# A change to a kernel

A Trainium2 kernel in Tile. Each change is traced through the code before it is run; then its result is given, and at the end why.

## The inputs

From the reference program:

~~~python
D_MODEL = 2048
BATCH = 1
SEQ = 256
DEPTH = 1
N_MIXERS = 3
N_HEADS = 16
HEAD_DIM = D_MODEL // N_HEADS
D_FF = 4 * D_MODEL
CONV_WIDTH = 31
MOBA_BLOCK = 256
MOBA_TOPK = 3
MOBA_Q_CHUNK = 16
FOX_Q_BLOCK = 128
NORM_EPS = 1e-6
NEG_INF = -1e30
LAYER_MIXERS = tuple(i % N_MIXERS for i in range(DEPTH))
N_CONV = LAYER_MIXERS.count(0)
N_MOBA = LAYER_MIXERS.count(1)
N_FOX = LAYER_MIXERS.count(2)
HEAD_DIM_2 = 128
N_HEADS_A = D_MODEL // 256
N_KV_A = max(1, N_HEADS_A // 4)
N_HEADS_B = D_MODEL // 256
GRID_W = 64
NA_ROWS = 8
NA_COLS = 16
Q_BLOCK = 128
ROPE_THETA = 10000.0
ROPE_AXIS_DIM = HEAD_DIM_2 // 2
D_FF_2 = -(-(8 * D_MODEL) // (3 * 256)) * 256
IN_SPLITS = (
    N_HEADS_A * HEAD_DIM_2,
    N_KV_A * HEAD_DIM_2,
    N_KV_A * HEAD_DIM_2,
    N_HEADS_B * HEAD_DIM_2,
    N_HEADS_B * HEAD_DIM_2,
    N_HEADS_B * HEAD_DIM_2,
    D_MODEL,
    D_MODEL,
)
D_IN = sum(IN_SPLITS)
_drawn_inputs = setup_inputs
def setup_inputs(seed=0):
    out = dict(first_inputs(seed))
    for name, value in second_inputs(seed + 1).items():
        if name != "x":
            out[name + "_2"] = value
    return out
def setup_inputs(seed=0):
    import zlib
    import numpy as np
    out = dict(_drawn_inputs(seed))
    spreads = {}
    factors = {'norm1_g': 4.596,
     'norm2_g': 3.33,
     'conv_b_in': 4.764,
     'conv_ln_g': 4.229,
     'conv_ln_b': 4.739,
     'conv_b_out': 2.927,
     'b_ada_2': 5.749,
     'norm1_w_2': 8.0,
     'q_norm_w_2': 8.0,
     'k_norm_w_2': 8.0,
     'nat_rpb_2': 51.242,
     'norm2_w_2': 6.909,
     'conv_dw_b': 3.667}
    for name, (base, spread) in spreads.items():
        noise = np.random.default_rng([zlib.crc32(name.encode()), seed]).standard_normal(out[name].shape)
        drawn = base * np.exp(spread * noise) if base else spread * noise
        out[name] = jnp.asarray(drawn.astype(out[name].dtype))
    for name, factor in factors.items():
        out[name] = (out[name] * factor).astype(out[name].dtype)
    return out
~~~

## The kernel

This version passes the check below. Parts that the changes do not touch are left out, as marked.

~~~python
import math
from contextlib import ExitStack, contextmanager
import numpy as np
import concourse.bass as bass
import concourse.tile as tile
from concourse import mybir
F32 = mybir.dt.float32
F32R = mybir.dt.float32r
AF = mybir.ActivationFunctionType
ALU = mybir.AluOpType
AX = mybir.AxisListType
P = 128
D = 2048
KB = D // P
S = 256
HD = 128
GRID_W = 64
NA_ROWS = 8
NA_COLS = 16
CONV_W = 31
D_FF = 8192
D_FF2 = 5632
EPS = 1e-6
SCALE = HD ** -0.5
FF_GROUPS = (16, 14, 14)
AHEAD = 1
CONV_PACE = 1.1
LN_STEPS = 6
WOUT_PACE = 1.2
MLP_PACE = 0.64
MERGE_PACE = 1.5
FFN_PACE = 0.18
QKV_PACE = 0.3
EARLY = 6
SLICES = 8
NATIVE = (8, 11, 14)
PE_CONV = (4, 10, 14, 15)
POOL_CONV = (1, 3, 5, 7, 9, 12)
NPROD = 8
NU = 7
PAD = 4
TAPS = 8
POOL_TAPS = 8
LAG = 2
RING = 6
QKV_ORDER = [8, 9, 10, 11, *range(8)] + [b + i for i in range(8) for b in (12, 20, 28)]
_VEC = [
    ("c", 16), ("c_2", 16), ("norm1_g", 16), ("norm2_g", 16), ("mod_b", 96),
    ("conv_b_in", 32), ("conv_dw_b", 16), ("conv_ln_g", 16), ("conv_ln_b", 16),
    ("conv_b_out", 16), ("norm1_w_2", 16), ("norm2_w_2", 16), ("b_ada_2", 96),
    ("final_w_2", 16), ("q_norm_w_2", 1), ("k_norm_w_2", 1), ("conv_dw_w", 16 * CONV_W),
    ("conv_pe_w", 32 * len(PE_CONV)),
]
VOFF = {}
# ... lines 55 to 58 left out
NVEC = _o
C_ID, C_COS, C_SIN, C_ROT, C_FLIP, C_MASK, C_REP, NCONST = 0, 128, 384, 640, 768, 896, 960, 992
class Builder:
    def __init__(self, ctx, tc, a):
        self.tc, self.nc, self.a = tc, tc.nc, a
        pool = lambda n, b, **k: ctx.enter_context(tc.tile_pool(name=n, bufs=b, **k))
        self.big = pool("big", 1)
        self.wp = pool("wp", 4)
        self.sp = pool("sp", 4)
        self.tp = pool("tp", 8)
        self.ps = pool("ps", 5, space=bass.MemoryType.PSUM)
        self.n = 0
        self.jobs = []
        self.rate = self.due = 0.0
        self.stages = []
        self.between = None
        self.plan, self.ahead = self.weights(), []
    @contextmanager
    def in_order(self):
        block = self.nc.cur_bb.bb.instructions
        n = len(block)
        yield
        last = {}
        for i in block[n:]:
            if i.engine in last:
                self.tc.add_manual_dep(
                    i, last[i.engine],
                    mybir.DependencyInfo(mybir.DependencyClass.NoSync, mybir.DependencyReason.DATA),
                    reason="in_order")
            last[i.engine] = i.name
    def nm(self, s):
        self.n += 1
        return f"{s}_{self.n}"
    def t1(self, w=S):
        return self.tp.tile([P, w], F32, tag="t1", name=self.nm("t1"))
    def t2(self):
        return self.tp.tile([P, 2, S], F32, tag="t2", bufs=2, name=self.nm("t2"))
    def small(self, w=16):
        return self.tp.tile([P, w], F32, tag="sm", bufs=4, name=self.nm("sm"))
    def keep(self, shape, name):
        return self.big.tile(shape, F32, tag=name, name=name)
    def mmps(self):
        return self.ps.tile([P, 2 * S], F32, tag="mm", name=self.nm("mm"))
    def aux(self):
        return self.ps.tile([P, 2 * S], F32, tag="aux", bufs=3, name=self.nm("aux"))
    def vec(self, name, i=0, n=1):
        o = VOFF[name] + i
        return self.vecs[:, o:o + n]
    def split(self, hi, lo, src):
        self.nc.scalar.copy(hi, src)
        self.nc.vector.tensor_tensor(out=lo, in0=src, in1=hi, op=ALU.subtract)
    def weights(self):
        a = self.a
        out = []
        for j in range(EARLY, 16):
            out += [(a["conv_in"][16 + j], 16, j not in NATIVE), (a["conv_in"][j], 16)]
        out += [(a["conv_out"][j], 16) for j in range(16)]
        for g in range(4):
            out += [(a["w1"][g * 16 + j], 16) for j in range(16)]
            out += [(a["w2"][j][:, g * D:(g + 1) * D], 16) for j in range(16)]
        out += [(a["win"][b], 16) for b in QKV_ORDER]
        out += [(a["win"][b], 16) for b in (36, 52)]
        for j in range(16):
            if j < 15:
                out += [(a["win"][b + j + 1], 16) for b in (36, 52)]
            out.append((a["oab"][j], 16))
        out += [(a["wout"][j], 16) for j in range(16)]
        f0 = 0
        for n in FF_GROUPS:
            out += [((a["wg"] if j % 2 == 0 else a["wu"])[f0 + j // 2], 16) for j in range(2 * n)]
            out += [(a["wd"][j][:, f0 * P:(f0 + n) * P], n) for j in range(16)]
            f0 += n
        return out
    def take(self):
        while self.plan and len(self.ahead) <= AHEAD:
            self.ahead.append(self.load_w(*self.plan.pop(0)))
        return self.ahead.pop(0)
    def load_w(self, src, nk=16, parted=True):
        w = self.wp.tile([P, nk, P], F32, tag="wf", name=self.nm("wf"))
        self.nc.sync.dma_start(out=w, in_=src.rearrange("p (k c) -> p k c", c=P))
        if not parted:
            return w
        parts = []
        for k0 in range(0, nk, 8):
            n = min(8, nk - k0)
            wh = self.sp.tile([P, n, P], F32R, tag="wh", name=self.nm("wh"))
            wl = self.sp.tile([P, n, P], F32R, tag="wl", name=self.nm("wl"))
            self.nc.scalar.copy(wh, w[:, k0:k0 + n, :])
            if self.between:
                self.between()
            self.nc.vector.tensor_tensor(out=wl, in0=w[:, k0:k0 + n, :], in1=wh, op=ALU.subtract)
            parts.append((wh, wl))
        return parts
    def mm(self, ps, w, k, x, first, last):
        wh, wl = w[k // 8]
        h, l = wh[:, k % 8, :], wl[:, k % 8, :]
        for i, (a, b) in enumerate(((h, 0), (h, 1), (l, 0))):
            self.nc.tensor.matmul(ps, lhsT=a, rhs=x[:, b], start=(first and i == 0), stop=(last and i == 2))
    def mm_group(self, ws, x, ks, xs=None):
        xs = xs or ks
        pss = [self.mmps()[:, :S] for _ in ws]
        for i, (k, kx) in enumerate(zip(ks, xs)):
            for ps, w in zip(pss, ws):
                self.mm(ps, w, k, x[:, kx], i == 0, i == len(ks) - 1)
        return pss
    def linear(self, n, x, nk, evict, step=None, lead=3):
        j = 0
        while j < n:
            g = lead if j == 0 else 1
            g = min(g, n - j)
            ws = [self.take() for i in range(g)]
            pss = self.mm_group(ws, x, list(range(nk)))
            for i in range(g):
                evict(j + i, pss[i])
                if step:
                    step()
            j += g
    def mod_part(self, src, part, cvec, bias, out):
        nc = self.nc
        H = D // 2
        red = self.small()
        for half in range(2):
            acc = self.wp.tile([P, H], F32, tag="acc", bufs=1, name=self.nm("acc"))
            c0 = part * D + half * H
            for k in range(0, KB, 2):
                w = self.wp.tile([P, 2, H], F32, tag="wf", name=self.nm("wm"))
                nc.sync.dma_start(out=w, in_=src[k * P:(k + 2) * P, c0:c0 + H].rearrange("(k p) c -> p k c", p=P))
                for i in range(2):
                    if k + i == 0:
                        nc.vector.tensor_scalar_mul(acc, w[:, 0], cvec[:, 0:1])
                    else:
                        nc.vector.scalar_tensor_tensor(out=acc, in0=w[:, i], scalar=cvec[:, k + i:k + i + 1], in1=acc,
                                                       op0=ALU.mult, op1=ALU.add)
                yield
            for g in range(2):
                tr = self.aux()
                for j in range(4):
                    nc.tensor.transpose(tr[:, j * P:(j + 1) * P], acc[:, (4 * g + j) * P:(4 * g + j + 1) * P],
                                        self.ident)
                nc.vector.tensor_reduce(out=red[:, 8 * half + 4 * g:8 * half + 4 * g + 4],
                                        in_=tr.rearrange("p (j k) -> p j k", k=P), op=ALU.add, axis=AX.X)
        nc.vector.tensor_add(out=out, in0=red, in1=bias)
        yield
    def mod_part_pe(self, src, part, cpad, bias, out):
        nc = self.nc
        row = self.aux()
        for k in range(KB):
            w = self.wp.tile([P, D], F32, tag="wf", name=self.nm("wm"))
            nc.sync.dma_start(out=w, in_=src[k * P:(k + 1) * P, part * D:(part + 1) * D])
            for j in range(4):
                nc.tensor.matmul(row[32 * j:32 * j + 32, :], lhsT=cpad[:, k], rhs=w[:, j * 512:(j + 1) * 512],
                                 start=(k == 0), stop=(k == KB - 1), skip_group_check=True)
            yield
        rows = self.t2().rearrange("p a t -> p (a t)")
        nc.scalar.copy(rows, row)
        tr = self.aux()
        for b in range(4):
            nc.tensor.transpose(tr[:, b * P:(b + 1) * P], rows[:, b * P:(b + 1) * P], self.ident)
        nc.vector.tensor_tensor(out=out.rearrange("p (j b) -> p j b", j=4),
                                in0=tr.rearrange("p (b j c) -> p j b c", b=4, j=4)[:, :, :, 0],
                                in1=bias.rearrange("p (j b) -> p j b", j=4), op=ALU.add)
        yield
    def run(self, gen):
        for _ in gen:
            pass
    def pace(self, rate, wait=0):
        self.rate, self.due = rate, -wait * rate
    def step(self, n=None):
        self.due += self.rate if n is None else n
        while self.due >= 1 and self.jobs:
            self.due -= 1
            while self.jobs:
                try:
                    next(self.jobs[0])
                    break
                except StopIteration:
                    self.jobs.pop(0)
        if not self.jobs:
            self.due = 0.0
    def flush(self):
        while self.jobs:
            self.step(1)
    def advance(self):
        for g in list(self.stages):
            try:
                next(g)
            except StopIteration:
                self.stages.remove(g)
    def rstd(self, ps, out=None):
        nc = self.nc
        v, y, t = self.t1(), self.t1(), self.t1()
        nc.scalar.activation(y, ps, AF.Abs_reciprocal_sqrt, bias=self.eps)
        nc.vector.tensor_scalar_add(v, ps, EPS)
        nc.vector.tensor_tensor(out=t, in0=y, in1=y, op=ALU.mult)
        nc.vector.scalar_tensor_tensor(out=t, in0=t, scalar=-0.5, in1=v, op0=ALU.mult, op1=ALU.mult)
        r = self.t1() if out is None else out
        nc.vector.scalar_tensor_tensor(out=r, in0=t, scalar=1.5, in1=y, op0=ALU.add, op1=ALU.mult)
        return r
    def warm_rsqrt(self, src):
        d = self.small(1)
        self.nc.scalar.activation(d, src, AF.Abs_reciprocal_sqrt, scale=0.0, bias=self.eps)
    def square_sum(self, ps, src, j):
        nc = self.nc
        if j == 0:
            self.sqs = self.tp.tile([P, S], F32, tag="sqs", bufs=1, name=self.nm("sqs"))
            nc.scalar.activation(self.sqs, src, AF.Square)
            return
        sq = self.t1()
        nc.scalar.activation(sq, src, AF.Square)
        if j < KB - 1:
            nc.vector.tensor_tensor(out=self.sqs, in0=self.sqs, in1=sq, op=ALU.add)
        if j == KB - 2:
            nc.tensor.matmul(ps, lhsT=self.ones_d, rhs=self.sqs, start=True, stop=False)
        if j == KB - 1:
            nc.tensor.matmul(ps, lhsT=self.ones_d, rhs=sq, start=False, stop=True)
    def sq_into(self, ps, src, first, last, ones=None):
        sq = self.t1()
        self.nc.scalar.activation(sq, src, AF.Square)
        self.nc.tensor.matmul(ps, lhsT=self.ones_d if ones is None else ones, rhs=sq, start=first, stop=last)
    def norm_to(self, dst, ps, a, b):
        nc = self.nc
        r = self.rstd(ps)
        for kb in range(KB):
            h = self.t1()
            nc.vector.scalar_tensor_tensor(out=h, in0=self.x[:, kb], scalar=a[:, kb:kb + 1], in1=r,
                                           op0=ALU.mult, op1=ALU.mult)
            nc.scalar.activation(dst[:, kb, 0], h, AF.Identity, bias=b[:, kb:kb + 1])
            nc.vector.scalar_tensor_tensor(out=dst[:, kb, 1], in0=h, scalar=b[:, kb:kb + 1], in1=dst[:, kb, 0],
                                           op0=ALU.add, op1=ALU.subtract)
    def gain(self, name, sc, g):
        t = self.keep([P, 16], name)
        self.nc.vector.scalar_tensor_tensor(out=t, in0=sc, scalar=1.0, in1=g, op0=ALU.add, op1=ALU.mult)
        return t
    def actHL(self, tag):
        t = self.big.tile([P, KB * 2 * S + 64], F32R, tag=tag, name=self.nm(tag))
        return t[:, 4:4 + KB * 2 * S].rearrange("p (k a t) -> p k a t", a=2, t=S)
    def head_norm_rope(self, q, w):
        nc = self.nc
        ps = self.aux()
        self.sq_into(ps[:, :S], q, True, True, ones=self.ones_h)
        r = self.rstd(ps[:, :S])
        nc.vector.scalar_tensor_tensor(out=q, in0=q, scalar=w, in1=r, op0=ALU.mult, op1=ALU.mult)
        yield
        yield
        rot = self.aux()
        nc.tensor.matmul(rot[:, :S], lhsT=self.rot, rhs=q, start=True, stop=True)
        ta, tb = self.t1(), self.t1()
        nc.vector.tensor_tensor(out=ta, in0=q, in1=self.cos, op=ALU.mult)
        nc.vector.tensor_tensor(out=tb, in0=rot[:, :S], in1=self.sin, op=ALU.mult)
        nc.vector.tensor_tensor(out=q, in0=ta, in1=tb, op=ALU.add)
    def tokens_first(self, v, out):
        nc = self.nc
        tr = self.aux()
        for kb in range(2):
            nc.tensor.transpose(tr[:, kb * P:(kb + 1) * P], v[:, kb * P:(kb + 1) * P], self.ident)
        nc.scalar.copy(out, tr[:, :S])
    def attend(self, q, k, v, dst, bias=None):
        nc = self.nc
        sc = self.aux()
        for b in range(2):
            nc.tensor.matmul(sc[:, b * S:(b + 1) * S], lhsT=q[:, b * P:(b + 1) * P], rhs=k,
                             start=(b == 0), stop=(b == 1), skip_group_check=True)
        p = self.t2()
        m, l = self.small(2), self.small(2)
        if bias is None:
            src = sc.rearrange("p (b k) -> p b k", b=2)
            scale = SCALE
        else:
            src = p
            scale = 1.0
            for b in range(2):
                nc.vector.scalar_tensor_tensor(out=p[:, b], in0=sc[:, b * S:(b + 1) * S], scalar=SCALE, in1=bias[b],
                                               op0=ALU.mult, op1=ALU.add)
        nc.vector.tensor_reduce(out=m, in_=src, op=ALU.max, axis=AX.X)
        nc.vector.tensor_scalar_mul(m, m, -scale)
        for b in range(2):
# ... lines 335 to 342 left out
        for kb in range(2):
# ... lines 344 to 349 left out
        for kb in range(2):
            nc.tensor.matmul(o[:, :S], lhsT=v[:, kb * P:(kb + 1) * P], rhs=pt[:, kb], start=(kb == 0), stop=(kb == 1))
        self.split(dst[:, 0], dst[:, 1], o[:, :S])
    def build(self):
# ... lines 354 to 369 left out
        self.eps = self.keep([P, 1], "eps")
        nc.vector.memset(self.eps, EPS)
        self.ones_h = self.keep([P, P], "ones_h")
# ... lines 373 to 376 left out
        mod = lambda b, i: mods[:, b * 96 + i * 16:b * 96 + (i + 1) * 16]
# ... lines 378 to 384 left out
        def mod_job_pe(i):
            return self.mod_part_pe(a["mod_w"], i - 2, cpad, self.vec("mod_b", i * 16, 16), mod(0, i))
        def mod_job(b, i):
            return self.mod_part(a["mod_w"] if b == 0 else a["w_ada"], i if b else i - 2, sc[:, b * 16:(b + 1) * 16],
                                 self.vec("mod_b" if b == 0 else "b_ada_2", i * 16, 16), mod(b, i))
        SH1, SC1, G1, SH2, SC2, G2 = range(6)
        front = self.big.tile([P, 2 * KB * S], F32, tag="uHL", name="front")
# ... lines 392 to 394 left out
        slots = self.big.tile([P, 4, D], F32, tag="m", name="slots")
        ring = [slots[:, n] for n in range(4)]
        ring += [front[:, KB * S + n * D:KB * S + (n + 1) * D] for n in range(RING - 4)]
        KS = KB // SLICES
        W = KS * P
        def load_mod(n):
            if n < 4 * SLICES:
                nc.sync.dma_start(out=ring[n % RING], in_=a["mod_a"][n // 4, n % 4])
        def load_early(s):
            out = []
            for c0, n in ((0, 8), (8, 4)):
                w = self.wp.tile([P, n * W], F32, tag="wf", name=self.nm("we"))
                nc.sync.dma_start(out=w, in_=a["cin0"][s][:, c0 * W:(c0 + n) * W])
                out += [w[:, q * W:(q + 4) * W] for q in range(0, n, 4)]
            return out
        def mod_slice(s):
            row = self.aux()
            for g in range(4):
                for i in range(4):
                    nc.tensor.matmul(row[32 * i:32 * i + 32, :], lhsT=cpad[:, 4 * g + i],
                                     rhs=ring[(4 * s + g) % RING][:, i * 512:(i + 1) * 512], start=(g == 0),
                                     stop=(g == 3), skip_group_check=True)
                load_mod(4 * s + g + RING)
            rows = self.t2().rearrange("p a t -> p (a t)")
            nc.scalar.copy(rows, row)
            return rows
        def scaled(s):
            for kb in range(s * KS, (s + 1) * KS):
                nc.vector.tensor_tensor(out=xn[:, kb], in0=x[:, kb], in1=r, op=ALU.mult)
        def h_slice(s, rows):
            tr = self.aux()
            for b in range(4):
                nc.tensor.matmul(tr[:, b:b + 1], lhsT=rows[:, b * P:(b + 1) * P], rhs=sel, start=(b == 0),
                                 stop=(b == 3), skip_group_check=True)
            k0 = s * KS
            scl, shf, av = mod(0, SC1)[:, k0:k0 + KS], mod(0, SH1)[:, k0:k0 + KS], a1[:, k0:k0 + KS]
            nc.vector.tensor_tensor(out=scl, in0=tr[:, :KS], in1=self.vec("mod_b", SC1 * 16 + k0, KS), op=ALU.add)
            nc.vector.scalar_tensor_tensor(out=av, in0=scl, scalar=1.0, in1=self.vec("norm1_g", k0, KS),
                                           op0=ALU.add, op1=ALU.mult)
            nc.vector.tensor_tensor(out=shf, in0=tr[:, KS:2 * KS], in1=self.vec("mod_b", SH1 * 16 + k0, KS),
                                    op=ALU.add)
            for kb in range(k0, k0 + KS):
                nc.scalar.activation(xn[:, kb], xn[:, kb], AF.Identity, scale=a1[:, kb:kb + 1],
                                     bias=mod(0, SH1)[:, kb:kb + 1])
                self.split(h[:, kb, 0], h[:, kb, 1], xn[:, kb])
        def split_early(w):
            wh = self.sp.tile([P, 4, KS, P], F32R, tag="wh", name=self.nm("wh"))
            wl = self.sp.tile([P, 4, KS, P], F32R, tag="wl", name=self.nm("wl"))
            self.split(wh.rearrange("p c k n -> p (c k n)"), wl.rearrange("p c k n -> p (c k n)"), w)
            return wh, wl
        def early(s, q, part, cs=range(4)):
            wh, wl = part
            for c in cs:
                i, half = divmod(4 * q + c, 2)
                dst = pairs[i][:, half * S:(half + 1) * S]
                for kk in range(KS):
                    k = s * KS + kk
                    for n, (w, b) in enumerate(((wh, 0), (wh, 1), (wl, 0))):
                        nc.tensor.matmul(dst, lhsT=w[:, c, kk], rhs=h[:, k, b],
                                         start=(k == 0 and n == 0 and half == 0),
                                         stop=(k == KB - 1 and n == 2 and half == 1), skip_group_check=True)
        pairs = [self.mmps() for i in range(EARLY - 1)] + [self.aux()]
        for n in range(4):
            load_mod(n)
        we = load_early(0)
        nc.sync.dma_start(out=const[:, :late_c], in_=a["const"][:, :late_c])
        we1 = load_early(1)
        for n in range(4, RING):
            load_mod(n)
        st = self.aux()
        for kb in range(KB):
            self.square_sum(st[:, :S], x[:, kb], kb)
        r = self.rstd(st[:, :S], out=self.tp.tile([P, S], F32, tag="rs", bufs=1, name="rs"))
        scaled(0)
        rows = mod_slice(0)
        parts = [split_early(we[0])]
        h_slice(0, rows)
        parts += [split_early(we[1]), split_early(we[2])]
        scaled(1)
        wait = []
        queues = {"dve": [], "pool": [], "pe": []}
        live = {}
        clock = [0]
        late, summed = [], []
        def into_mean(now):
            for due, i in [t for t in late if t[0] <= now]:
                late.remove((due, i))
                nc.tensor.matmul(mean[:, :S], lhsT=self.ones_d, rhs=co[:, i], start=not summed,
                                 stop=(len(summed) == KB - 1))
                summed.append(i)
        def tap(i, j):
            return self.vec("conv_dw_w", i * CONV_W + j)
        def done(i):
            late.append((clock[0] + LAG, i))
            del live[i % NU]
        def conv_pe(i, u):
            n = PE_CONV.index(i)
            wd, rep = wdiag[:, n % 2], reps[:, n % 2]
            wt = self.vec("conv_pe_w", 32 * n, 32)
            nc.vector.tensor_tensor(out=wd.rearrange("p (g c) -> p g c", c=32),
                                    in0=const[:, C_REP:C_REP + 32].unsqueeze(1).to_broadcast([P, 32, 32]),
                                    in1=wt.unsqueeze(2).to_broadcast([P, 32, 32]), op=ALU.mult)
            yield
            for gg in range(0, 4, 2):
                ps = self.mmps()
                for g in (gg, gg + 1):
                    for j in range(4):
                        nc.tensor.matmul(ps[32 * j:32 * j + 32, (g - gg) * S:(g - gg + 1) * S],
                                         lhsT=self.ident[:, 32 * g:32 * g + 32], rhs=u[:, PAD - j:PAD - j + S],
                                         start=(g == gg), stop=(g == gg + 1), skip_group_check=True)
                nc.scalar.copy(rep[:, gg * S:(gg + 2) * S], ps)
            yield
            acc = self.mmps()
            for q in range(8):
                for g in range(4):
                    w = wd[:, (8 * g + q) * 32:(8 * g + q + 1) * 32]
                    nc.tensor.matmul(acc[32 * g:32 * g + 32, 4 * q:S], lhsT=w,
                                     rhs=rep[:, g * S:(g + 1) * S - 4 * q], start=(q == 0), stop=(q == 7),
                                     skip_group_check=True)
            nc.scalar.activation(co[:, i], acc[:, :S], AF.Identity, bias=self.vec("conv_dw_b", i))
            done(i)
            yield
        def conv_pool(i, u):
            dst = co[:, i]
            nc.scalar.activation(dst, u[:, PAD:], AF.Identity, scale=tap(i, CONV_W - 1),
                                 bias=self.vec("conv_dw_b", i))
            for j in range(CONV_W - 2, -1, -1):
                s = CONV_W - 1 - j
                pr = prods[:, j % NPROD, :S - s]
                nc.scalar.activation(pr, u[:, PAD:PAD + S - s], AF.Identity, scale=tap(i, j))
                nc.gpsimd.tensor_tensor(out=dst[:, s:], in0=dst[:, s:], in1=pr, op=ALU.add)
                if j == 0:
                    done(i)
                yield
        def conv_dve(i, u):
            acc = self.mmps()[:, :S]
            nc.vector.tensor_scalar_mul(acc, u[:, PAD:], tap(i, CONV_W - 1))
            for j in range(CONV_W - 2, -1, -1):
                s = CONV_W - 1 - j
                nc.vector.scalar_tensor_tensor(out=acc[:, s:], in0=u[:, PAD:PAD + S - s], scalar=tap(i, j),
                                               in1=acc[:, s:], op0=ALU.mult, op1=ALU.add)
                if j == 0:
                    nc.scalar.activation(co[:, i], acc, AF.Identity, bias=self.vec("conv_dw_b", i))
                    done(i)
                yield
        def taps(**n):
            for name, count in n.items():
                q = queues[name]
                while q and count:
                    try:
                        next(q[0])
                        count -= 1
                    except StopIteration:
                        q.pop(0)
        def glu(i, a_ps, sg):
            while i % NU in live:
                taps(**{live[i % NU]: 1})
            u = us[:, i % NU]
            nc.vector.scalar_tensor_tensor(out=u[:, PAD:], in0=a_ps, scalar=self.vec("conv_b_in", i), in1=sg,
                                           op0=ALU.add, op1=ALU.mult)
            kind = "pe" if i in PE_CONV else "pool" if i in POOL_CONV else "dve"
            live[i % NU] = kind
            queues[kind].append({"pe": conv_pe, "pool": conv_pool, "dve": conv_dve}[kind](i, u))
        def early_glu(i):
            sg = self.t1()
            nc.scalar.activation(sg, pairs[i][:, :S], AF.Sigmoid, bias=self.vec("conv_b_in", i + 16))
            glu(i, pairs[i][:, S:], sg)
        for s in range(SLICES):
# ... lines 563 to 580 left out
            else:
                room = self.big.tile([P, KB * S + NU * (PAD + S) + 8 * S], F32, tag="m", name="room")
# ... lines 583 to 603 left out
        def turn():
            clock[0] += 1
            self.step()
            taps(dve=TAPS - 4, pool=POOL_TAPS, pe=1)
            into_mean(clock[0])
        for i in range(EARLY, KB):
# ... lines 610 to 617 left out
            turn()
            nc.scalar.activation(sg, ps[:, :S], AF.Sigmoid, bias=self.vec("conv_b_in", i + 16))
            ps = self.mm_group([w], h, range(KB))[0]
            if i < KB - 1:
                w = self.take()
            turn()
            glu(i, ps[:, :S], sg)
        self.between = None
        while any(queues.values()):
            clock[0] += 1
# ... lines 628 to 631 left out
        while len(self.jobs) > 2:
            self.step(1)
        var = self.aux()
        mn = self.t1()
        nc.scalar.copy(mn, mean[:, :S])
        for kb in range(KB):
            (nc.gpsimd if kb % 8 in (2, 5, 7) else nc.vector).tensor_tensor(
                out=co[:, kb], in0=co[:, kb], in1=mn, op=ALU.subtract)
            self.sq_into(var[:, :S], co[:, kb], kb == 0, kb == KB - 1)
            if kb % 2:
                self.step(LN_STEPS / 8)
        r = self.rstd(var[:, :S])
        pinned.close()
        self.pace(WOUT_PACE)
        s = self.actHL("uHL")
        for kb in range(KB):
            nc.vector.tensor_tensor(out=co[:, kb], in0=co[:, kb], in1=r, op=ALU.mult)
            t = self.t1()
            nc.scalar.activation(t, co[:, kb], AF.Silu, scale=self.vec("conv_ln_g", kb),
                                 bias=self.vec("conv_ln_b", kb))
            self.split(s[:, kb, 0], s[:, kb, 1], t)
        def residual(j, ps, g, stat, part=None):
            src = x[:, j]
            if part is not None:
                src = part[:, j]
                nc.vector.scalar_tensor_tensor(out=src, in0=src, scalar=g[:, j:j + 1], in1=x[:, j],
                                               op0=ALU.mult, op1=ALU.add)
            nc.vector.scalar_tensor_tensor(out=x[:, j], in0=ps, scalar=g[:, j:j + 1], in1=src,
                                           op0=ALU.mult, op1=ALU.add)
            self.square_sum(stat, x[:, j], j)
        def partial(j, ps, part, first):
            if first:
                nc.scalar.copy(part[:, j], ps)
            else:
                nc.vector.tensor_tensor(out=part[:, j], in0=part[:, j], in1=ps, op=ALU.add)
        g1 = self.keep([P, 36], "g1")[:, :16]
        nc.vector.tensor_scalar_add(g1, mod(0, G1), 1.0)
        st = self.aux()
        for j in range(16):
            ps = self.mm_group([self.take()], s, range(KB))[0]
            t = self.t1()
            nc.scalar.activation(t, ps[:, :S], AF.Identity, bias=self.vec("conv_b_out", j))
            nc.vector.scalar_tensor_tensor(out=x[:, j], in0=t, scalar=g1[:, j:j + 1], in1=x[:, j],
                                           op0=ALU.mult, op1=ALU.add)
            self.square_sum(st[:, :S], x[:, j], j)
            self.step()
        self.flush()
        a2 = self.gain("a2", mod(0, SC2), self.vec("norm2_g", 0, 16))
        h = self.actHL("hHL")
        self.norm_to(h, st[:, :S], a2, mod(0, SH2))
        self.flush()
        self.jobs = [mod_job(0, G2)] + [mod_job(1, i) for i in (SC1, SH1, G1)]
        self.pace(MLP_PACE, 4)
        g2 = self.keep([P, 16], "g2")
        st = self.aux()
        ya = self.big.tile([P, KB, S], F32, tag="m", name="ya1")
        for g in range(4):
            u = self.actHL("uHL")
            def ev_up(j, ps, u=u):
                r, v = self.t1(), self.t1()
                nc.scalar.activation(r, ps, AF.Relu)
                nc.scalar.activation(v, r, AF.Square)
                self.split(u[:, j, 0], u[:, j, 1], v)
            self.linear(16, h, KB, ev_up, step=self.step,
                        lead=3 if g == 0 else 1)
            if g < 3:
                self.linear(16, u, KB, lambda j, ps, g=g: partial(j, ps, ya, g == 0), step=self.step, lead=1)
            else:
                self.flush()
                nc.vector.tensor_scalar_add(g2, mod(0, G2), 1.0)
                self.linear(16, u, KB, lambda j, ps: residual(j, ps, g2, st[:, :S], ya), lead=1)
        self.flush()
        a3 = self.gain("a3", mod(1, SC1), self.vec("norm1_w_2", 0, 16))
        h = self.actHL("hHL")
        self.norm_to(h, st[:, :S], a3, mod(1, SH1))
        NB = 8 * 6 * GRID_W
        att = self.big.tile([P, NB + 19 * S], F32, tag="m", name="att")
        bias = att[:, :NB].rearrange("p (h i c) -> p h i c", h=8, i=6)
        rows = att[:, NB:].rearrange("p (n t) -> p n t", t=S)
        kv, qg, vr = rows[:, 0:4], rows[:, 4:12], rows[:, 16:19]
        qk = rows[:, 12:16].rearrange("p (i n) t -> p i n t", n=2)
        rpb = a["rpb"]
        def build_bias():
            for hh in range(8):
                raw = self.t2().rearrange("p a t -> p (a t)")[:, :6 * GRID_W]
                for rl in range(2):
                    src = bass.AP(tensor=rpb.tensor, offset=(hh * 15 + 5 - rl) * 127, ap=[[1, 64], [127, 6], [1, 64]])
                    nc.sync.dma_start(out=raw[rl * 64:(rl + 1) * 64].rearrange("p (i c) -> p i c", i=6), in_=src)
                yield
                ps = self.aux()
                nc.tensor.matmul(ps[:, :6 * GRID_W], lhsT=self.flip, rhs=raw, start=True, stop=True)
                nc.vector.tensor_tensor(out=bias[:, hh], in0=ps[:, :6 * GRID_W].rearrange("p (i c) -> p i c", i=6),
                                        in1=mask.unsqueeze(1).to_broadcast([P, 6, GRID_W]), op=ALU.add)
        y = self.actHL("uHL")
        self.stages = [build_bias()]
        def value(t, out):
            self.tokens_first(t, out)
            yield
        def gqa(i):
            yield from self.attend(qg[:, i], kv[:, i // 4], kv[:, 2 + i // 4], y[:, i])
        def nat(t, i):
            v = vr[:, i % 3]
            self.tokens_first(t, v)
            bb = bias[:, i].rearrange("p i c -> p (i c)")
            yield from self.attend(qk[:, i % 2, 0], qk[:, i % 2, 1], v, y[:, 8 + i],
                                   bias=(bb[:, 2 * GRID_W:6 * GRID_W], bb[:, :4 * GRID_W]))
        def ev_qkv(j, ps):
            blk = QKV_ORDER[j]
            new = None
            if blk < 10:
                t = qg[:, blk] if blk < 8 else kv[:, blk - 8]
                nc.scalar.copy(t, ps)
                new = self.head_norm_rope(t, self.vec("q_norm_w_2" if blk < 8 else "k_norm_w_2"))
            elif blk < 12:
                t = self.t1()
                nc.scalar.copy(t, ps)
                new = value(t, kv[:, blk - 8])
            elif blk < 28:
                n, i = (blk - 12) // 8, (blk - 12) % 8
                nc.scalar.copy(qk[:, i % 2, n], ps)
                if n:
                    new = gqa(i)
            else:
                t = self.t1()
                nc.scalar.copy(t, ps)
                new = nat(t, blk - 28)
            self.advance()
            if new is not None:
                self.stages.append(new)
        self.jobs = [mod_job(1, SC2), mod_job(1, SH2)]
        self.pace(QKV_PACE)
        self.linear(len(QKV_ORDER), h, KB, ev_qkv, step=self.step)
        m = self.actHL("m")
        def gates(j):
            out = []
            for b in (36 + j, 52 + j):
                g = self.t1()
                nc.scalar.activation(g, self.mm_group([self.take()], h, range(16))[0], AF.Sigmoid)
                out.append(g)
                self.advance()
            return out
        nxt = gates(0)
        for j in range(16):
            sa, sb = nxt
            if j < 15:
                nxt = gates(j + 1)
            while self.stages:
                self.advance()
            w = self.take()
            oa = self.mm_group([w], y, range(8))[0]
            nc.vector.tensor_tensor(out=sa, in0=sa, in1=oa, op=ALU.mult)
            ob = self.mm_group([w], y, range(8, 16))[0]
            nc.vector.tensor_tensor(out=sb, in0=sb, in1=ob, op=ALU.mult)
            nc.vector.tensor_tensor(out=sa, in0=sa, in1=sb, op=ALU.add)
            self.split(m[:, j, 0], m[:, j, 1], sa)
            self.step(MERGE_PACE)
        self.flush()
        self.warm_rsqrt(sb[:, 0:1])
        st = self.aux()
        self.linear(16, m, KB,
                    lambda j, ps: residual(j, ps, mod(1, G1), st[:, :S]), lead=1)
        a4 = self.gain("a4", mod(1, SC2), self.vec("norm2_w_2", 0, 16))
        h = self.actHL("hHL")
        self.norm_to(h, st[:, :S], a4, mod(1, SH2))
        self.jobs = [mod_job(1, G2)]
        self.pace(FFN_PACE, 4)
        st = self.aux()
        ya = self.big.tile([P, KB, S], F32, tag="m", name="ya2")
        f0 = 0
        for gi, n in enumerate(FF_GROUPS):
            u = self.actHL("uHL")
            tmp = {}
            def ev_ff(j, ps, u=u, tmp=tmp):
                if j % 2 == 0:
                    g = self.t1()
                    nc.scalar.activation(g, ps, AF.Silu)
                    tmp[j] = g
                else:
                    g = tmp.pop(j - 1)
                    v = self.t1()
                    nc.vector.tensor_tensor(out=v, in0=ps, in1=g, op=ALU.mult)
                    self.split(u[:, j // 2, 0], u[:, j // 2, 1], v)
            self.linear(2 * n, h, KB, ev_ff,
                        step=self.step, lead=3 if gi == 0 else 1)
            if gi < 2:
                self.linear(16, u, n, lambda j, ps, gi=gi: partial(j, ps, ya, gi == 0), step=self.step, lead=1)
            else:
                self.flush()
                self.warm_rsqrt(u[:, n - 1, 0, 0:1])
                def ev_last(j, ps):
                    residual(j, ps, mod(1, G2), st[:, :S], ya)
                    if j < KB - 1:
                        nc.scalar.activation(ya[:, j], x[:, j], AF.Identity, scale=self.vec("final_w_2", j))
                self.linear(16, u, n, ev_last, lead=1)
            f0 += n
        r = self.rstd(st[:, :S])
        out = a["out"].rearrange("p (k t) -> p k t", t=S)
        k0 = 0
        for n in (4, 4, 4, 2, 2):
            for kb in range(k0, k0 + n):
                if kb < KB - 1:
                    nc.vector.tensor_tensor(out=ya[:, kb], in0=ya[:, kb], in1=r, op=ALU.mult)
                else:
                    nc.vector.scalar_tensor_tensor(out=ya[:, kb], in0=x[:, kb], scalar=self.vec("final_w_2", kb),
                                                   in1=r, op0=ALU.mult, op1=ALU.mult)
            nc.sync.dma_start(out=out[:, k0:k0 + n], in_=ya[:, k0:k0 + n])
            k0 += n
def _constants():
    f = np.float32
    t = np.arange(S)
    inv = (f(10000.0) ** (-np.arange(0, 64, 2, dtype=f) / f(64))).astype(f)
    ang = np.concatenate([(t // GRID_W).astype(f)[:, None] * inv, (t % GRID_W).astype(f)[:, None] * inv], axis=1)
    c = np.zeros((P, NCONST), f)
    c[:, C_COS:C_COS + S] = np.repeat(np.cos(ang).T, 2, axis=0)
    c[:, C_SIN:C_SIN + S] = np.repeat(np.sin(ang).T, 2, axis=0)
    for i in range(HD // 2):
        c[2 * i + 1, C_ROT + 2 * i] = -1.0
        c[2 * i, C_ROT + 2 * i + 1] = 1.0
    for r in range(2):
        for i in range(GRID_W):
            c[r * GRID_W + GRID_W - 1 - i, C_FLIP + r * GRID_W + i] = 1.0
    c[:, C_ID:C_ID + P] = np.eye(P, dtype=f)
    col = np.arange(P) % GRID_W
    cs = np.clip(col - NA_COLS // 2, 0, GRID_W - NA_COLS)[:, None]
    kc = np.arange(GRID_W)[None]
    c[:, C_REP:C_REP + 32] = np.tile(np.eye(32, dtype=f), (4, 1))
    c[:, C_MASK:C_MASK + GRID_W] = np.where((kc >= cs) & (kc < cs + NA_COLS), 0.0, -1e30)
    return c
def _blocks(w):
    k, n = w.shape
    return np.ascontiguousarray(w.reshape(k // P, P, n // P, P).transpose(2, 1, 0, 3)).reshape(n // P, P, k)
def _slices(w):
    n = D // SLICES
    v = w[:, :2 * D].reshape(4, 4, P, 2, SLICES, n)[:, :, :, ::-1]
    return np.ascontiguousarray(v.transpose(4, 0, 2, 1, 3, 5)).reshape(SLICES, 4, P, 8 * n)
def _early(blocks):
    order = [b + i for i in range(EARLY) for b in (KB, 0)]
    v = blocks[order].reshape(2 * EARLY, P, SLICES, KB // SLICES, P)
    return np.ascontiguousarray(v.transpose(2, 1, 0, 3, 4)).reshape(SLICES, P, -1)
def _packed_taps(w, b):
    v = np.pad(w[::-1, b * P:(b + 1) * P], ((0, 1), (0, 0)))
    return np.ascontiguousarray(v.reshape(8, 4, 4, 32).transpose(1, 3, 2, 0)).reshape(P, 32)
def _layout(i):
    i = {k: np.asarray(v) for k, v in i.items()}
    cols = []
    for name, w in _VEC:
# ... lines 878 to 881 left out
        if name == "conv_dw_w":
            v = v[0].reshape(CONV_W, KB, P).transpose(2, 1, 0).reshape(P, -1)
        else:
            v = v.reshape(w, P).T
        cols.append(v)
# ... lines 887 to 906 left out
def kernel(**inputs):
# ... lines 908 to 912 left out
    for name, arr in arrays.items():
        a[name] = nc.dram_tensor(f"in_{name}_dram", arr.shape, mybir.dt.from_np(arr.dtype), kind="ExternalInput").ap()
    a["out"] = nc.dram_tensor("out_0_dram", (P, KB * S), F32, kind="ExternalOutput").ap()
# ... lines 916 to 921 left out
~~~

## The check

Each version is built for the chip and then run in the instruction-level simulator with its race detector on. The run must end, and the outputs must be finite and agree with the reference within bounds. A version can fail by a data race, a semaphore race, a deadlock, NaN or inf, wrong values, a read of memory that it has not written, or a refusal by the build. The simulator fills memory that was never written with NaN and refuses most reads of bytes that still belong to an earlier tile. Tile gives a tile its slot at its first write; tiles of one tag take their slots in the order in which the code first writes them, while other ready work may be reordered; a deadlock over slots is found when the kernel is built.

## Change 1, to the kernel above

~~~diff
--- before.py
+++ after.py
@@ -72,14 +72,17 @@
         self.rate = self.due = 0.0
         self.stages = []
         self.between = None
+        self.held = ExitStack()
         self.plan, self.ahead = self.weights(), []
     @contextmanager
-    def in_order(self):
+    def in_order(self, engine=None):
         block = self.nc.cur_bb.bb.instructions
         n = len(block)
         yield
         last = {}
         for i in block[n:]:
+            if engine is not None and i.engine != engine:
+                continue
             if i.engine in last:
                 self.tc.add_manual_dep(
                     i, last[i.engine],
@@ -161,15 +164,18 @@
             for ps, w in zip(pss, ws):
                 self.mm(ps, w, k, x[:, kx], i == 0, i == len(ks) - 1)
         return pss
-    def linear(self, n, x, nk, evict, step=None, lead=3):
+    def linear(self, n, x, nk, evict, step=None, lead=3, to_norm=False):
         j = 0
         while j < n:
             g = lead if j == 0 else 1
             g = min(g, n - j)
             ws = [self.take() for i in range(g)]
+            if to_norm and j == n - 1:
+                self.held.enter_context(self.in_order(mybir.EngineType.PE))
             pss = self.mm_group(ws, x, list(range(nk)))
             for i in range(g):
                 evict(j + i, pss[i])
+                self.held.close()
                 if step:
                     step()
             j += g
@@ -244,11 +250,14 @@
                 next(g)
             except StopIteration:
                 self.stages.remove(g)
-    def rstd(self, ps, out=None):
+    def rstd(self, ps, out=None, eps=True):
         nc = self.nc
-        v, y, t = self.t1(), self.t1(), self.t1()
-        nc.scalar.activation(y, ps, AF.Abs_reciprocal_sqrt, bias=self.eps)
-        nc.vector.tensor_scalar_add(v, ps, EPS)
+        v, y, t = self.t1() if eps else ps, self.t1(), self.t1()
+        if eps:
+            nc.scalar.activation(y, ps, AF.Abs_reciprocal_sqrt, bias=self.eps)
+            nc.vector.tensor_scalar_add(v, ps, EPS)
+        else:
+            nc.scalar.activation(y, ps, AF.Abs_reciprocal_sqrt)
         nc.vector.tensor_tensor(out=t, in0=y, in1=y, op=ALU.mult)
         nc.vector.scalar_tensor_tensor(out=t, in0=t, scalar=-0.5, in1=v, op0=ALU.mult, op1=ALU.mult)
         r = self.t1() if out is None else out
@@ -257,27 +266,36 @@
     def warm_rsqrt(self, src):
         d = self.small(1)
         self.nc.scalar.activation(d, src, AF.Abs_reciprocal_sqrt, scale=0.0, bias=self.eps)
-    def square_sum(self, ps, src, j):
+    def keep_busy(self, ps, n):
+        for _ in range(n):
+            self.nc.tensor.matmul(ps[:, :S], lhsT=self.ones_h, rhs=self.x[:, 0], start=True, stop=True)
+    def square_sum(self, ps, src, j, busy=(2, 4)):
         nc = self.nc
         if j == 0:
             self.sqs = self.tp.tile([P, S], F32, tag="sqs", bufs=1, name=self.nm("sqs"))
             nc.scalar.activation(self.sqs, src, AF.Square)
             return
         sq = self.t1()
-        nc.scalar.activation(sq, src, AF.Square)
         if j < KB - 1:
-            nc.vector.tensor_tensor(out=self.sqs, in0=self.sqs, in1=sq, op=ALU.add)
+            nc.scalar.activation(sq, src, AF.Square)
+            nc.vector.scalar_tensor_tensor(out=self.sqs, in0=self.sqs, scalar=KB * EPS if j == 1 else 0.0, in1=sq,
+                                           op0=ALU.add, op1=ALU.add)
+        else:
+            nc.vector.tensor_tensor(out=sq, in0=src, in1=src, op=ALU.mult)
         if j == KB - 2:
             nc.tensor.matmul(ps, lhsT=self.ones_d, rhs=self.sqs, start=True, stop=False)
         if j == KB - 1:
+            spare = self.mmps() if sum(busy) else None
+            self.keep_busy(spare, busy[0])
             nc.tensor.matmul(ps, lhsT=self.ones_d, rhs=sq, start=False, stop=True)
+            self.keep_busy(spare, busy[1])
     def sq_into(self, ps, src, first, last, ones=None):
         sq = self.t1()
         self.nc.scalar.activation(sq, src, AF.Square)
         self.nc.tensor.matmul(ps, lhsT=self.ones_d if ones is None else ones, rhs=sq, start=first, stop=last)
     def norm_to(self, dst, ps, a, b):
         nc = self.nc
-        r = self.rstd(ps)
+        r = self.rstd(ps, eps=False)
         for kb in range(KB):
             h = self.t1()
             nc.vector.scalar_tensor_tensor(out=h, in0=self.x[:, kb], scalar=a[:, kb:kb + 1], in1=r,
@@ -463,8 +481,8 @@
             load_mod(n)
         st = self.aux()
         for kb in range(KB):
-            self.square_sum(st[:, :S], x[:, kb], kb)
-        r = self.rstd(st[:, :S], out=self.tp.tile([P, S], F32, tag="rs", bufs=1, name="rs"))
+            self.square_sum(st[:, :S], x[:, kb], kb, busy=(0, 0))
+        r = self.rstd(st[:, :S], out=self.tp.tile([P, S], F32, tag="rs", bufs=1, name="rs"), eps=False)
         scaled(0)
         rows = mod_slice(0)
         parts = [split_early(we[0])]
@@ -668,12 +686,16 @@
         nc.vector.tensor_scalar_add(g1, mod(0, G1), 1.0)
         st = self.aux()
         for j in range(16):
-            ps = self.mm_group([self.take()], s, range(KB))[0]
+            w = self.take()
+            if j == KB - 1:
+                self.held.enter_context(self.in_order(mybir.EngineType.PE))
+            ps = self.mm_group([w], s, range(KB))[0]
             t = self.t1()
             nc.scalar.activation(t, ps[:, :S], AF.Identity, bias=self.vec("conv_b_out", j))
             nc.vector.scalar_tensor_tensor(out=x[:, j], in0=t, scalar=g1[:, j:j + 1], in1=x[:, j],
                                            op0=ALU.mult, op1=ALU.add)
             self.square_sum(st[:, :S], x[:, j], j)
+            self.held.close()
             self.step()
         self.flush()
         a2 = self.gain("a2", mod(0, SC2), self.vec("norm2_g", 0, 16))
@@ -699,7 +721,7 @@
             else:
                 self.flush()
                 nc.vector.tensor_scalar_add(g2, mod(0, G2), 1.0)
-                self.linear(16, u, KB, lambda j, ps: residual(j, ps, g2, st[:, :S], ya), lead=1)
+                self.linear(16, u, KB, lambda j, ps: residual(j, ps, g2, st[:, :S], ya), lead=1, to_norm=True)
         self.flush()
         a3 = self.gain("a3", mod(1, SC1), self.vec("norm1_w_2", 0, 16))
         h = self.actHL("hHL")
@@ -789,7 +811,7 @@
         self.warm_rsqrt(sb[:, 0:1])
         st = self.aux()
         self.linear(16, m, KB,
-                    lambda j, ps: residual(j, ps, mod(1, G1), st[:, :S]), lead=1)
+                    lambda j, ps: residual(j, ps, mod(1, G1), st[:, :S]), lead=1, to_norm=True)
         a4 = self.gain("a4", mod(1, SC2), self.vec("norm2_w_2", 0, 16))
         h = self.actHL("hHL")
         self.norm_to(h, st[:, :S], a4, mod(1, SH2))
@@ -824,16 +846,16 @@
                         nc.scalar.activation(ya[:, j], x[:, j], AF.Identity, scale=self.vec("final_w_2", j))
                 self.linear(16, u, n, ev_last, lead=1)
             f0 += n
-        r = self.rstd(st[:, :S])
+        r = self.rstd(st[:, :S], eps=False)
         out = a["out"].rearrange("p (k t) -> p k t", t=S)
         k0 = 0
         for n in (4, 4, 4, 2, 2):
-            for kb in range(k0, k0 + n):
-                if kb < KB - 1:
-                    nc.vector.tensor_tensor(out=ya[:, kb], in0=ya[:, kb], in1=r, op=ALU.mult)
-                else:
-                    nc.vector.scalar_tensor_tensor(out=ya[:, kb], in0=x[:, kb], scalar=self.vec("final_w_2", kb),
-                                                   in1=r, op0=ALU.mult, op1=ALU.mult)
+            m = min(n, KB - 1 - k0)
+            nc.vector.tensor_tensor(out=ya[:, k0:k0 + m], in0=ya[:, k0:k0 + m],
+                                    in1=r.unsqueeze(1).to_broadcast([P, m, S]), op=ALU.mult)
+            if m < n:
+                nc.vector.scalar_tensor_tensor(out=ya[:, KB - 1], in0=x[:, KB - 1], scalar=self.vec("final_w_2", KB - 1),
+                                               in1=r, op0=ALU.mult, op1=ALU.mult)
             nc.sync.dma_start(out=out[:, k0:k0 + n], in_=ya[:, k0:k0 + n])
             k0 += n
 def _constants():
~~~

### Trace

1. The diff, hunk by hunk.
 - `__init__`: adds `self.held = ExitStack()`; no memory.
 - `in_order(engine=None)`: skips instructions of other engines.
 - `linear(..., to_norm=False)`: at `j == n - 1` opens a PE-only ordered region, closed after `evict`.
 - `rstd(..., eps=True)`: with `eps=False`, `v` is `ps` itself (a PSUM AP), and both the bias and the add of EPS go.
 - `keep_busy`: n matmuls into an "mm" bank.
 - `square_sum`: adds `KB * EPS` at j=1, squares block 15 on the vector engine, and takes `spare` from tag "mm".
 - `norm_to`: `eps=False`.
 - First norm: `busy=(0, 0)`, `eps=False`, out tag "rs".
 - conv_out loop: `take()` is hoisted, and the region opens at j=15.
 - Two `linear` calls get `to_norm=True`.
 - Output: grouped multiply by a broadcast `r`, over `ya` and `x`.

2. Does EPS still enter once? Each of the 128 partitions of `sqs` gets `KB * EPS` = 1.6e-5 at j=1 only; j=2..14 add 0.0. `ones_d` is filled in an unprinted line, but the old code treats its product as the mean, so its entries must be 1/2048. The column sum gives 128 * 16 * EPS / 2048 = EPS. `norm_to`, the first norm and the last norm all read a `ps` filled by `square_sum`, so all three get it. The two other users, `head_norm_rope` and `rstd(var[:, :S])`, are fed by `sq_into`, which adds nothing, and they keep the default `eps=True`. No norm gets it twice or never. A sum of 16 squares beside 1.6e-5 loses only fp32 rounding of the epsilon.

3. Trips of `square_sum`. j=0: Square goes into `sqs`, then return. j=1: `sqs = (sqs + 1.6e-5) + sq`. j=7: `(sqs + 0.0) + sq`. j=14: add, then `matmul(ps, ones_d, sqs, start=True, stop=False)`. j=15: `sq = src*src` by the vector engine, then the closing matmul with `start=False`. The sq tile at 15 is written before its matmul reads it. At j=15, `sqs` is untouched, so the j=14 matmul has blocks 0..14 and the last has block 15. All 16 are counted once.

4. Operand legality of the vector square: `in0=src, in1=src` is x[:, 15] in SBUF, starting in the same quadrant, with an SBUF result. In `rstd` with `v = ps`, `scalar_tensor_tensor(out=t, in0=t, scalar=-0.5, in1=v)` has a single PSUM input. The Trainium skill's PSUM page allows one PSUM tensor input for a VectorE instruction, and only a second reads as zeros. `t = y*y` reads SBUF only. `ps` is not written by `rstd`: t, y and r receive the writes, so using it as `v` destroys nothing.

5. Does the vector read of the statistics bank meet the scalar read of the same bank? `y` is produced by the activation reading `ps`; `t = y*y` needs `y`, and the next op needs `t`. The scalar read has therefore completed before the vector read begins, by data dependence that Tile synchronizes.

6. The activation without bias: `nc.scalar.activation(y, ps, AF.Abs_reciprocal_sqrt)` computes func(scale*in + 0). Its input is mean + EPS, positive, so no infinity arises. The Newton step uses the same quantity in `v`, giving y*(1.5 - 0.5*v*y*y). The algebra is unchanged.

7. What do the `keep_busy` matmuls read and write? lhsT is `ones_h`, [128,128] F32; rhs is x[:, 0], [128,256] F32; the output is 256 fp32 columns, 1 KiB of a 2 KiB bank. `self.x` is already used under that name in `norm_to`. x[:, 0] was written at j=0 of the same loop and stays until a later residual, whose write Tile orders behind this read. Nothing reads `spare`, so its values reach no output.

8. Can `start=True` on `spare` clear the open statistics group? At j=15 the group in `st` is open (start at j=14). `first_mm` clears only the bank written, and `spare` is its own "mm" tile while `st` is "aux"; PSUM tiles are padded to a bank. The `has_written` bits of `st` survive, so the closing matmul adds.

9. Slots: 5 "mm" plus 3 "aux" = 8 banks, the whole PSUM; `spare` adds no bank. In the first norm `pairs` has created five "mm" tiles, which would be live across the slices once `early` writes them, after the norm. `busy=(0, 0)` gives `sum(busy) == 0`, `spare = None`, and `range(0)` never touches it. Closed there.

10. Slots in the other four norms. With `lead=1`, each block uses one "mm" tile, released when `evict` has read it. At j=15 the block's own tile and `spare` make two, with at most three older ones draining through scalar and vector reads that depend on earlier PE work only. In conv_out the convolution accumulators precede `s` and are drained by `while any(queues.values())`. No holder waits for `spare`.

11. Does the PE-only region form a cycle? Inside it stand, in code order, the block-15 matmuls, two spare matmuls, the closing matmul and four spare matmuls. Edges go from each to its predecessor. Eviction on scalar and vector lies between but depends only on the block-15 group. The spare matmuls need x[:, 0] and a slot, neither dependent on anything after them. `take()` comes before the region and `step()` after `close()`, so no job's transpose is inside. The j=14 matmul is outside, but the closing matmul's accumulation on `st` orders it.

12. `ExitStack` reuse: `close()` runs the pending exit and leaves the stack usable; with nothing entered it does nothing, as in every other `linear` trip. With n=16 and lead=1, `j == n - 1` is hit at 15, g=1, so one evict falls inside. `block[n:]` is read after the yield and covers exactly this span. Whether an earlier hidden `in_order` region encloses one of these cannot be seen, but edges would still follow code order. `mybir.EngineType.PE` is a new name; the printed lines do not confirm its spelling, though PE is the engine's internal name.

13. The output loop: k0=0,4,8 gives m=4; k0=12, n=2 gives m=min(2,3)=2; k0=14 gives m=min(2,1)=1 and m<n, so block 15 is written from x. Coverage is 0..15. ya[:, 0..14] hold x*final_w from `ev_last`; ya[:, 15] is overwritten before its store. `r.unsqueeze(1).to_broadcast([P, m, S])` matches the slice [P, m, S], using a stride-0 middle dimension as `mask.unsqueeze(1)` does. `r` is a whole tile rather than a slice; `tr.rearrange` shows whole tiles accept AP methods, which makes `unsqueeze` likely but not shown. Both inputs are SBUF. The in-place output has the same pattern as `in0`. Each store waits for its writers.

14. Does `m = min(...)` break a use of the merge tile named `m`? Its last use is `self.linear(16, m, KB, ...)`, already executed; `ev_last` and `residual` do not name `m`. The rebinding is harmless.

15. "t1" rotation: `rstd` with `eps=False` takes two or three tiles of the eight, fewer than before. `y` is written first, `t` second, `r` third; `sq` is read by its matmul soon after. No starvation.

16. Weighing: the riskiest new access is the `spare` write in a full PSUM while the `st` group is open. It closes by the separate bank of the "mm" tag and, in the first norm, by `busy=(0, 0)`. What remains is a builder name or method not confirmed in print. The forecast is that the version passes.

Verdict before the run: it passes the check (chance of passing: 88 in 100).

### Result

The version passed the check. It also gave the right result on a Trainium2 chip.

## Why change 1 passed

A near version deadlocked:

~~~text
DeadlockException: Deadlock detected!
Tile wh_518_4716 (needed by I-4718, InstTensorCopy from kernel.py::149) is waiting for a slot of tag 'wh' of pool 'sp' (bufs=4); all of that tag's slots are held by wh_475_4518, wh_477_4522, wh_513_4706, wh_515_4710.
Tile wf_552_5029 (needed by I-5030, InstDMACopy from kernel.py::141) is waiting for a slot of tag 'wf' of pool 'wp' (bufs=4); all of that tag's slots are held by wf_517_4714, wf_522_4724, wf_536_4899, wf_544_4964.
Tile t2_1570_13430 (needed by I-13431, InstDMACopy from kernel.py::741) is waiting for a slot of tag 't2' of pool 'tp' (bufs=2); all of that tag's slots are held by t2_1559_13401, t2_1561_13408.
[cut]
~~~

From that version to this one:

~~~diff
--- before.py
+++ after.py
@@ -174,8 +174,7 @@
                 self.held.enter_context(self.in_order(mybir.EngineType.PE))
             pss = self.mm_group(ws, x, list(range(nk)))
-            if j == 0:
-                self.held.close()
             for i in range(g):
                 evict(j + i, pss[i])
+                self.held.close()
                 if step:
                     step()
@@ -697,4 +696,5 @@
                                            op0=ALU.mult, op1=ALU.add)
             self.square_sum(st[:, :S], x[:, j], j)
+            self.held.close()
             self.step()
         self.flush()
~~~

The riskiest addition is the PE-only ordered region. It is safe because `self.held.close()` follows the evict of block 15, before `step()` and the next weights. It spans one weight, hence two `wh` parts, plus the spare and closing matmuls. `take()` comes before it.

In the near version, the region stayed open until a later `linear` had traced its first `mm_group` at j == 0. After conv_out, that group has `lead=3`. `mm_group` interleaves three weights at each k, while each weight fills two `wh` tiles and the tag has four slots.

The message fits: `wh_518_4716` waits while `wh_475`, `wh_477`, `wh_513` and `wh_515` hold all four. By the order of `take()` and the name counter, these are both parts of the first two weights, and `wh_518` is the third's first part. Forced code order puts the third weight's k=0 matmuls before the first weight's k=7 matmuls, whose completion would free `wh_475`. That closes the cycle.

The same `lead=3` group exists in the passing kernel, but without PE order edges the first two weights can run ahead and free slots. The deciding rule comes from the code and the message: an order edge must not put a slot's waiter before its releaser. The `wf` wait likely follows from it; for the `t2` wait the message names the two holders but not what keeps them from being released.

The trace in hindsight. The forecast was right. Recounted: 128 * 16 * EPS / 2048 = EPS; five `mm` plus three `aux` banks make 8; the output groups cover 0..15.

Step 11 decided it, with `take()` before the region and `step()` after `close()`, supported by step 12's one-evict span. Neither counted `wh` slots: one weight needs two of four inside the region, while a `lead=3` group needs six. The close was therefore correct, but its main danger went unnamed.

Step 2 rested on the unprinted fill of `ones_d`, step 10 partly on the drain loop's left-out lines, and step 12 on a possible hidden `in_order`. The result settles `mybir.EngineType.PE` and `r.unsqueeze(1)` as accepted, and the values as right.

To carry over. When a change forces code order on the PE, list every matmul group that the region covers and count the weight tiles it interleaves against the tag's slots. A group that needs more tiles than slots builds only if earlier tiles' matmuls may run ahead of later ones.
